# A change to a kernel

A Trainium2 kernel in raw Bass. Each change is traced through the code before it is run; then its result is given, and at the end why.

## The inputs

From the reference program:

~~~python
D_MODEL = 1024
BATCH = 1
SEQ = 1024
DEPTH = 1
MIX_WIDTH = D_MODEL
RWKV_WIDTH = MIX_WIDTH // 2
RWKV_HEAD_DIM = 64
RWKV_HEADS = RWKV_WIDTH // RWKV_HEAD_DIM
RWKV_DECAY_LORA = 64
RWKV_AAA_LORA = 64
RWKV_GATE_LORA = 128
RWKV_GN_EPS = 64e-5
GLA_WIDTH = MIX_WIDTH - RWKV_WIDTH
GLA_HEADS = 4
GLA_DV = GLA_WIDTH // GLA_HEADS
GLA_DK = GLA_DV // 2
GLA_KEY_WIDTH = GLA_HEADS * GLA_DK
GLA_GATE_LORA = 16
GLA_GATE_TEMP = 16.0
GLA_CHUNK = 64
CONV_WIDTH = 3
PLE_DIM = 256
D_FF = -(-8 * D_MODEL // (3 * 256)) * 256
NORM_EPS = 1e-6
RWKV_SPLITS = (RWKV_WIDTH, 2 * RWKV_WIDTH, 3 * RWKV_WIDTH,
               3 * RWKV_WIDTH + 2 * RWKV_DECAY_LORA,
               3 * RWKV_WIDTH + 2 * RWKV_DECAY_LORA + RWKV_AAA_LORA)
RWKV_IN_WIDTH = RWKV_SPLITS[-1] + RWKV_GATE_LORA
GLA_SPLITS = (2 * GLA_KEY_WIDTH + GLA_WIDTH, 2 * GLA_KEY_WIDTH + 2 * GLA_WIDTH)
GLA_IN_WIDTH = GLA_SPLITS[-1] + 2 * GLA_GATE_LORA
IN_WIDTH = RWKV_IN_WIDTH + GLA_IN_WIDTH
GRID_W = 64
def setup_inputs(seed=0):
    out = dict(first_inputs(seed))
    for name, value in second_inputs(seed + 1).items():
        if name != "x":
            out[name + "_2"] = value
    return out
def setup_inputs(seed=0):
    import zlib
    import numpy as np
    out = dict(_drawn_inputs(seed))
    spreads = {}
    factors = {'rwkv_ln_b': 5.857,
     'gla_a_up': 3.0,
     'ple_gate_b': 8.0,
     'ctx_2': 6.264,
     'c_ctx_2': 3.003,
     'b_ada_2': 3.407,
     'norm1_g_2': 8.0,
     'norm2_g_2': 22.074,
     'dw_bias_2': 36.919,
     'conv_ln_g_2': 51.803,
     'conv_ln_b_2': 47.371,
     'rpb_2': 25.1,
     'final_g_2': 21.769}
    for name, (base, spread) in spreads.items():
        noise = np.random.default_rng([zlib.crc32(name.encode()), seed]).standard_normal(out[name].shape)
        drawn = base * np.exp(spread * noise) if base else spread * noise
        out[name] = __import__('jax').numpy.asarray(drawn.astype(out[name].dtype))
    for name, factor in factors.items():
        out[name] = (out[name] * factor).astype(out[name].dtype)
    return out
~~~

## The kernel

This version passes the check below. Parts that the changes do not touch are left out, as marked.

~~~python
import math
from contextlib import ExitStack
import numpy as np
import concourse.bass as bass
from concourse import mybir
F32 = mybir.dt.float32
F32R = mybir.dt.float32r
ALU = mybir.AluOpType
ACTF = mybir.ActivationFunctionType
AX = mybir.AxisListType
PART = 128
TOK = 1024
HALF = 512
D = 1024
DC = D // PART
CH = 64
NBLK = TOK // PART
RW = 512
RPAIR = 4
LANES = 2 * RPAIR
LEVELS = 6
NSUB = 16
# ... lines 23 to 37 left out
def constants():
    c = {}
    f = np.float32
    c["ident"] = np.eye(PART, dtype=f)
    t = np.arange(PART)
    same = (t[:, None] // CH) == (t[None, :] // CH)
    s, q = t[:, None], t[None, :]
    c["tri"] = np.concatenate([DECAY * np.where(same, inc.astype(f) - 0.5, 0) for inc in (s <= q, s >= q)], 1).astype(f)
    tt = np.arange(CH)
    g, gm = np.zeros((2, CH, GSLOT, CH), f), np.zeros((2, CH, GLEV * CH + 1), f)
    for d in range(2):
        pos = tt if d == 0 else CH - 1 - tt
        ps, pq = pos[:, None], pos[None, :]
        for lev in range(GLEV):
            w = 2 ** lev
            mid = (pq // (2 * w)) * 2 * w + w
            g[d, :, lev + 1] = np.where(pq >= mid, (ps >= mid) & (ps <= pq), (ps > pq) & (ps < mid))
# ... lines 55 to 59 left out
    c["gsum"] = np.tile(g.transpose(1, 0, 2, 3).reshape(CH, -1), (2, 1))
    c["gla_mask"] = np.tile(gm.transpose(1, 0, 2).reshape(CH, -1), (2, 1))
    m = np.zeros((CH, 2, 2, CH), f)
    m[:, 0, 0] = tt[:, None] < tt[None, :]
    m[:, 0, 1] = tt[:, None] <= tt[None, :]
    m[:, 1, 0] = tt[:, None] > tt[None, :]
    m[:, 1, 1] = tt[:, None] >= tt[None, :]
    c["gram_mask"] = np.tile(m.reshape(CH, -1), (2, 1))
    lm = np.zeros((CH, LEVELS, 2, CH), f)
    for d in range(2):
        pos = tt if d == 0 else CH - 1 - tt
        for lev in range(LEVELS):
            w = 2 ** lev
            blk = pos // (2 * w)
# ... lines 74 to 80 stand in the diff
    c["head_sel"] = np.stack([t < CH, t >= CH], 1).astype(f)
    n = 16
    inv = (np.float32(10000.0) ** (-np.arange(n, dtype=f) / n)).astype(f)
    tok = np.arange(TOK)
    ch = np.arange(64)
    p = np.where((ch < 32)[:, None], (tok // GRID)[None, :], (tok % GRID)[None, :]).astype(f)
    ang = (p * inv[ch % n][:, None]).astype(f)
    sign = np.where((ch % 32) < 16, -1.0, 1.0).astype(f)[:, None]
    c["rope_cos"] = np.tile(np.cos(ang), (2, 1)).astype(f)
    c["rope_sin"] = np.tile(np.sin(ang) * sign, (2, 1)).astype(f)
    c["swap"] = (s == (q ^ 16)).astype(f)
    cs = np.clip(np.arange(GRID) - WIN_C // 2, 0, GRID - WIN_C)
    inside = (np.arange(GRID)[None, :] >= cs[:, None]) & (np.arange(GRID)[None, :] < cs[:, None] + WIN_C)
    c["col_mask"] = np.tile(np.where(inside, 0.0, NEG).astype(f), (2, 1))
# ... lines 95 to 98 left out
        self.sem, self.step, self.n, self.at = nc.alloc_semaphore(name), step, 0, {}
    def one(self, *name):
        self.n += 1
        if name:
            self.at[name] = self.n
        return self.sem, self.step
# ... lines 105 to 113 left out
class Engine(Count):
    def __init__(self, nc, name, eng):
        super().__init__(nc, name, 1)
        self.queue, self.e, self.seen = eng, Mute(), {}
    def wait_ge(self, *marks):
        for counter, n in marks:
            if counter.real and n > self.seen.get(counter, 0):
                self.seen[counter] = n
                self.e.wait_ge(counter.sem, n * counter.step)
# ... lines 123 to 141 left out
        self.rows, self.at, self.n = [], {}, 0
    def add(self, name, ap2d):
        self.at[name] = self.n
# ... lines 145 to 150 left out
class Kernel:
    def __init__(self, nc, ins, out):
        self.nc, self.i, self.out = nc, ins, out
        self.counters = []
        self.pe = self.engine("pe", nc.tensor)
        self.act = self.engine("act", nc.scalar)
        self.dve = self.engine("dve", nc.vector)
        self.pool = self.engine("pool", nc.gpsimd)
        self.sp = self.engine("sp", nc.sync)
        self.engines = (self.pe, self.act, self.dve, self.pool, self.sp)
        self.t_misc, self.t_h, self.t_st, self.t_in = (self.transfer(n) for n in ("t_misc", "t_h", "t_st", "t_in"))
        self.t_n, self.t_z, self.t_keep = (self.transfer(n) for n in ("t_n", "t_z", "t_keep"))
# ... lines 163 to 169 stand in the diff
        self.t_d = [self.transfer(f"t_d{n}") for n in range(2)]
        self.t_out = [self.transfer(f"t_out{n}") for n in range(2)]
        self.ps = nc.alloc_psum_tensor("ps", [PART, 8, HALF], F32)
        self.room, self.made, self.also = 0, 0, {}
        self.dram = {}
        for n, shape in (("h", (NBLK, PART, D)), ("rows", (4, D)), ("la", (NBLK, PART, 512)), ("sg", (2, NBLK + 1, PART, RW)), ("lo", (3, PART, TOK)),
                         ("nd", (2, LANES, 2, CH * CH + CH)), ("zd", (2, 8, 4, 2, 2, 16, 16)), ("v", (PART, 4, TOK)), ("y_gla", (PART, 4, TOK)),
                         ("rpb", (HEADS, RPB_R, GRID, PART))):
            self.dram[n] = nc.dram_tensor(f"{n}_dram", shape, F32, kind="Internal").ap()
    def engine(self, name, queue):
# ... lines 180 to 182 left out
    def transfer(self, name):
        t = Count(self.nc, name, 16)
        self.counters.append(t)
        return t
    def sb(self, name, shape, dt=F32):
        n = 4
        for s in shape[1:]:
            n *= s
        self.made += 1
        t = self.nc.alloc_sbuf_tensor_at(f"{name}_{self.made}", shape, dt, offset=self.base + self.room)
        self.room += -(-n // 32) * 32
        assert self.base + self.room <= self.nc.sbuf_usable_end, (name, self.room)
        return t
    def meet(self, me, name, *more):
        me.at["end", name] = me.n
        if more:
            self.also[name] = more
        me.wait_ge(*(other["end", name] for other in self.engines), *self.also.get(name, ()))
    def col(self, name, k=0, rows=PART):
        at = self.cols_at[name] + k
# ... lines 203 to 221 left out
        i, sb = self.i, self.sb
# ... lines 223 to 246 left out
        self.rows = sb("rows", [PART, self.nt, PART])
# ... lines 248 to 250 left out
    def plan_block1(self):
        sb = self.sb
# ... lines 253 to 307 left out
        put = self.put
# ... lines 309 to 312 left out
        self.r_alo, self.r_aup = put(144.0625, "r_alo", [CH, TOK]), put(148.0625, "r_aup", [CH, RW])
        self.r_hsel, self.r_omka, self.eye = put(151, "r_hsel", [PART, 2]), put(151.0625, "r_omka", [PART, 4]), put(150.5, "eye", [PART, CH])
        self.bb, self.kk = put(152, "r_bb", [PART, 4, TOK]), put(168, "r_kk", [PART, 4, TOK])
        self.r_wlo, self.r_sglo, self.r_inv = put(152, "r_wlo", [PART, TOK]), put(160, "r_sglo", [PART, TOK]), put(164, "r_inv", [PART, TOK])
        self.r_w0, self.r_sg, self.r_wup = put(96, "r_w0", [PART, 2, RW]), [put(100 + 4 * k, "r_sg", [PART, 2, RW]) for k in range(2)], put(108, "r_wup", [PART, RW])
        self.r_kw = [put(100 + 4 * k, "r_wide", [PART, TOK]) for k in range(2)]
        self.r_t = [put(at, "r_t", [PART, TOK]) for at in (96, 108, 96, 196)]
        self.mod_rows = put(148.0625, "mod_rows", [DC, 4 * PART])
        self.VT = put(96, "s_VT", [PART, NSUB, 4, CH])
        self.room = self.r0 + 112 * 1024
# ... lines 323 to 339 stand in the diff
        self.r_hsel2, self.r_v = put(122.5, "r_hsel", [PART, 2]), put(168, "r_v", [PART, 4, TOK])
        self.r_sq, self.r_wide = [put(at, "r_sq", [PART, TOK]) for at in (124, 128)], [put(at, "r_wide", [PART, TOK]) for at in (112, 136)]
    def split_ring(self, name):
        return [[self.sb(name + part, [PART, D], F32 if part == "r" else F32R) for k in range(2)] for part in "rhl"]
    def put(self, kb, name, shape, dt=F32):
        self.room = self.r0 + int(1024 * kb)
        return self.sb(name, shape, dt)
    def plan_tail(self):
        put, wide, rows = self.put, [PART, DC, TOK], [PART, NBLK, D]
# ... lines 349 to 473 left out
        sp, w = self.sp, blocks[j]
# ... lines 475 to 480 left out
        sp, w = self.sp, blocks[j]
# ... lines 482 to 492 left out
    def third_low_dve(self, tag, ring, blocks, j):
        dve, n = self.dve, blocks[j].shape[0] // PART * blocks[j].shape[1]
        dve.wait_ge(self.act[tag, "wh", j])
        dve.e.tensor_tensor(ring[2][j % 3][:, 0:n], ring[0][j % 3][:, 0:n], ring[1][j % 2][:, 0:n].bitcast(F32), ALU.subtract) \
# ... lines 497 to 503 left out
    def split_low(self, eng, tag, ring, blocks, j):
        n = blocks[j].shape[0] // PART * blocks[j].shape[1]
        eng.wait_ge(self.act[tag, "wh", j])
        if j >= 2:
            eng.wait_ge(self.pe[tag, j - 2])
        eng.e.tensor_tensor(ring[2][j % 2][:, 0:n], ring[0][j % 2][:, 0:n], ring[1][j % 2][:, 0:n].bitcast(F32), ALU.subtract) \
            .then_inc(*eng.one(tag, "wl", j))
# ... lines 511 to 566 left out
    def token_sums_pe(self, src, sel, col, nb, *name, bank=4):
        pe = self.pe
        for t in range(nb):
            mm = pe.e.matmul(self.ps[:, bank, col + 2 * t:col + 2 * t + 2], src[:, blk(t)], sel, start=True, stop=True)
        mm.then_inc(*pe.one(*name))
    def setup_sp(self):
        sp = self.sp
        sp.e.dma_start(self.ident[:], self.i["k_ident"]).then_inc(*self.t_misc.one("ident"))
        sp.wait_ge(self.dve["zeroed"])
        for at, k, src in self.columns.rows:
            sp.e.dma_start(self.rows[at % PART:at % PART + k, at // PART, 0:src.shape[1]], src).then_inc(*self.t_misc.one("rows"))
        self.meet(sp, "setup")
    def setup_pe(self):
        pe = self.pe
        pe.wait_ge(self.t_misc["rows"])
# ... lines 582 to 616 left out
        dve, at = self.dve, self.cols_at["norm_mix_pre"]
# ... lines 618 to 632 left out
    def gla_in_sp(self):
        sp, i, blocks = self.sp, self.i, self.gla_blocks()
# ... lines 635 to 641 left out
        for d in range(2):
            sp.e.dma_start(self.g_aup[16 * d:16 * d + 16, 256 * d:256 * d + 256], i["gla_a_up"][0, d]).then_inc(*self.t_misc.one())
            sp.e.dma_start(self.g_ab[:, 256 * d:256 * d + 256], i["gla_a_b"][0, d:d + 1, :].to_broadcast([PART, 256])) \
                .then_inc(*self.t_misc.one("g_ab"))
# ... lines 646 to 656 left out
        sp.e.dma_start(self.dram["la"].rearrange("n p c -> p n c"), self.g_la[:]).then_inc(*self.t_misc.one("la"))
        self.meet(sp, "gla_in", self.t_misc["la"], self.t_h["rpb"])
    def gla_in_pe(self):
        pe, blocks = self.pe, self.gla_blocks()
        def decays(t):
            pe.wait_ge(self.dve["alo"], self.t_misc["g_ab"], self.act["x_inv"])
# ... lines 663 to 666 left out
        after = {(j, 1): (lambda t=j - 2: decays(t)) for j in range(2, 6)}
        after[0, 1] = lambda: self.over_pe("x", NBLK, self.x_w[0][:].rearrange("p a b -> p (a b)"))
# ... lines 669 to 675 left out
        act, at, blocks = self.act, self.cols_at, self.gla_blocks()
# ... lines 677 to 711 left out
    def gla_in_dve(self):
# ... lines 713 to 726 left out
        for j in range(13):
# ... lines 728 to 738 left out
            elif j < 9:
                dve.c.tensor_scalar(o[:], z[:, 0:TOK], self.col("conv", n), None, ALU.mult).then_inc(*dve.one())
                dve.c.scalar_tensor_tensor(out=o[:], in0=z[:, 1:TOK + 1], scalar=self.col("conv", n + 8), in1=o[:], op0=ALU.mult, op1=ALU.add) \
                    .then_inc(*dve.one())
                dve.c.scalar_tensor_tensor(out=o[:], in0=z[:, 2:TOK + 2], scalar=self.col("conv", n + 16), in1=o[:], op0=ALU.mult, op1=ALU.add) \
# ... lines 744 to 746 left out
            for t in (2 * j - 4, 2 * j - 3) if 2 <= j < 6 else ():
                dve.wait_ge(self.pe["g_la", t], self.t_misc["g_ab"])
# ... lines 749 to 752 left out
            if j == 8:
                for n in range(2):
                    h = slice(4 * n, 4 * n + 4)
                    dve.wait_ge(self.act["ln", n])
                    dve.c.tensor_tensor(la[:, h], la[:, h], lb[:, h], ALU.subtract).then_inc(*dve.one("la", n))
# ... lines 758 to 761 left out
    def gla_scan_sp(self):
        sp, i, la = self.sp, self.i, self.dram["la"]
        sp.e.dma_start(self.g_eye[:], i["k_stack_eye"]).then_inc(*self.t_misc.one())
        sp.e.dma_start(self.gsum_raw[:], i["k_gsum"]).then_inc(*self.t_misc.one())
        sp.e.dma_start(self.gmask[:].rearrange("p a c -> p (a c)"), i["k_gla_mask"]).then_inc(*self.t_misc.one("gmask"))
# ... lines 767 to 779 left out
        at = self.gla_chunk(u)[d] * CH
# ... lines 781 to 797 left out
    def gla_scan_pe(self):
# ... lines 799 to 807 left out
        pe.wait_ge(act["gsum"], act["g_VT", 3], dve["g_VT", 7], self.t_misc["gmask"])
# ... lines 809 to 862 left out
    def gla_scan_act(self):
        pe, act, dve, ps = self.pe, self.act, self.dve, self.ps
        L = [slice(0, 2), slice(2, 4)]
        self.gla_high_act(0)
        act.wait_ge(self.t_misc["gmask"])
# ... lines 868 to 909 left out
    def gla_scan_dve(self):
        pe, act, dve, ps = self.pe, self.act, self.dve, self.ps
        L = [slice(0, 2), slice(2, 4)]
# ... lines 913 to 916 left out
        dve.wait_ge(act["gsum"], self.t_misc["gmask"])
# ... lines 918 to 927 left out
        for u in range(-2, NSUB):
# ... lines 929 to 940 left out
            if 0 <= u < NSUB - 1:
                S = self.g_S[(u + 1) % 2][:].rearrange("p (d l) v -> p d (l v)", d=2)
# ... lines 943 to 970 left out
    def gla_out_dve(self):
        dve = self.dve
        self.rsqrt_dve("go", 64, [self.pe["go_sums", 3]], ALU.mult, 1.0 / PART, ALU.add, 1e-6)
        for h in range(4):
# ... lines 975 to 979 left out
            dve.c.scalar_tensor_tensor(out=two(y), in0=two(y), scalar=self.col("gla_norm"), in1=self.ps[:, 6:8, :], op0=ALU.mult, op1=ALU.mult) \
# ... lines 981 to 991 left out
    def rwkv_dst(self, j):
        if j >= 3:
            return self.rkv[:, j + 1 if j < 7 else (j - 7) % 4, :], self.col("mu", (j + 1) % 12 if j < 11 else j - 11), PART
        return ((self.r_wlo[:], self.col("mu", 12), PART), (self.r_alo[:], self.col("mu_a", 0, CH), CH),
                (self.r_sglo[:], self.col("mu_g"), PART))[j]
    def rwkv_in_sp(self):
        sp, i, blocks, sg = self.sp, self.i, self.rwkv_blocks(), self.dram["sg"]
# ... lines 999 to 1002 left out
        for dst, src in ((self.r_hsel[:], i["k_head_sel"]), (self.r_aup[:], i["rwkv_a_up"][0]), (self.eye[:], i["k_stack_eye"])):
            sp.e.dma_start(dst, src).then_inc(*self.t_misc.one())
        for d in range(2):
            sp.e.dma_start(self.r_wup[CH * d:CH * d + CH, :], i["rwkv_w_up"][0, d]).then_inc(*self.t_misc.one())
            sp.e.dma_start(self.r_w0[:, d, :], i["rwkv_w0"][0, d:d + 1, :].to_broadcast([PART, RW])).then_inc(*self.t_misc.one("r_small"))
        def store(job):
            if job and job[0] == "sg":
                n = job[1]
                sp.wait_ge(self.act["sg", n])
                sp.e.dma_start(sg[0, n], self.r_sg[n % 2][:, 0]).then_inc(*self.t_r[n].one())
                sp.e.dma_start(sg[1, NBLK - 1 - n], self.r_sg[n % 2][:, 1]).then_inc(*self.t_r[n].one("sg", n))
        for j in range(15):
            store(self.RJOBS.get((j, 0)))
# ... lines 1016 to 1020 left out
            store(self.RJOBS.get((j, 1)))
# ... lines 1022 to 1026 left out
        for t, n in ((self.tri[:].rearrange("p a b -> p (a b)"), i["k_tri"]), (self.gram_mask[:].rearrange("p a b c -> p (a b c)"), i["k_gram_mask"]),
                     (self.lev_mask[:].rearrange("p a b c -> p (a b c)"), i["k_lev_mask"][:, 4 * 2 * CH:])):
            sp.e.dma_start(t, n).then_inc(*self.t_misc.one())
# ... lines 1030 to 1032 left out
        sp.e.dma_start(self.eye16[:].rearrange("p d b c -> p (d b c)"), i["k_eye16"]).then_inc(*self.t_misc.one("r_const"))
# ... lines 1034 to 1037 left out
    def rwkv_job_pe(self, kind, n):
        pe, act, dve, ps = self.pe, self.act, self.dve, self.ps
        if kind == "sg":
            pe.wait_ge(self.t_misc["r_small"], act["r_wlo"], dve["sg", n - 1] if n else act["xr_inv"])
# ... lines 1042 to 1060 left out
        else:
            pe.wait_ge(dve["r_sh", 7 + n], act["VT", n - 1] if n else act["av", 2])
            for b in range(NSUB):
                for H in H01:
                    tr = pe.e.matmul(ps[H, 6 + b // 8, (b % 8) * CH:(b % 8 + 1) * CH], self.rkv[H, n, b * CH:(b + 1) * CH], self.eye[H, :], start=True, stop=True)
            tr.then_inc(*pe.one("VT", n))
    def rwkv_in_pe(self):
        blocks, after = self.rwkv_blocks(), {}
# ... lines 1069 to 1080 left out
        self.pe.wait_ge(self.t_misc["r_const"], self.act["av", 3])
# ... lines 1082 to 1088 left out
    def rwkv_job_act(self, kind, n):
# ... lines 1090 to 1093 left out
        elif kind == "av":
# ... lines 1095 to 1099 left out
            act.e.activation(two(self.bb[:, n, :]), self.ps[:, 6:8, :], ACTF.Sigmoid, bias=self.col("rwkv_a0", n)).then_inc(*act.one("av", n))
            act.wait_ge(act["av", n])
            act.e.activation(self.r_t[n][:], self.bb[:, n, :], ACTF.Identity, scale=self.col("rwkv_k_a", n), bias=self.r_omka[:, n:n + 1]) \
# ... lines 1103 to 1110 left out
    def rwkv_in_act(self):
# ... lines 1112 to 1117 left out
        for j in range(15):
# ... lines 1119 to 1129 left out
            elif 4 <= j < 8:
                c = j - 4
                act.wait_ge(dve["r_sh", 3 + c])
                act.e.activation(self.kk[:, c, :], self.rkv[:, 4 + c, :], ACTF.Square, scale=self.col("rwkv_k_k", c)).then_inc(*act.one("kk_sq", c))
# ... lines 1134 to 1139 left out
    def rwkv_job_dve(self, kind, n):
# ... lines 1141 to 1151 left out
        elif kind == "over":
            dve.wait_ge(pe["kk%d" % n, "over"])
            dve.c.scalar_tensor_tensor(out=two(self.kk[:, n, :]), in0=two(self.rkv[:, 4 + n, :]), scalar=self.col("rwkv_k_k", n), in1=self.ps[:, 6:8, :],
# ... lines 1155 to 1170 left out
    def rwkv_in_dve(self):
# ... lines 1172 to 1179 left out
        for j in range(15):
# ... lines 1181 to 1191 left out
            dve.c.scalar_tensor_tensor(out=s[0:rows], in0=s[0:rows], scalar=0.5, in1=z[0:rows, 1:TOK + 1], op0=ALU.mult, op1=ALU.subtract) \
# ... lines 1193 to 1208 left out
        self.ada_gain_dve()
        dve.wait_ge(self.pe["mod_rows"])
        dve.e.tensor_copy(self.mod_rows[:], self.ps[0:DC, 5, :]).then_inc(*dve.one("mod_rows"))
        self.meet(dve, "rwkv_in")
    def rwkv_zero_pool(self):
        pool = self.pool
        pool.wait_ge(self.pe["r", 14])
        for x in (self.ZZ[0][:], self.ZZ[1][:], self.B[:, 0:4, :]):
            pool.e.memset(x, 0.0).then_inc(*pool.one())
    def blocks_there(self, eng, counter, n, xs):
# ... lines 1219 to 1230 stand in the diff
    def rwkv_scan_sp(self):
        sp, sg, pe, dve = self.sp, self.dram["sg"], self.pe, self.dve
        nd, zd = self.dram["nd"], self.dram["zd"]
# ... lines 1234 to 1256 stand in the diff
                         (self.r_sglo2[:], self.dram["lo"][2])):
            sp.e.dma_start(dst, src).then_inc(*self.t_misc.one("ro"))
        sp.e.dma_start(self.r_v[:], self.dram["v"]).then_inc(*self.t_keep.one("v_back"))
        self.meet(sp, "rwkv_scan", self.t_misc["ro"], self.t_keep["v_back"])
    def hb(self, d, b, at=0):
        return self.ps[:, 4 * d + b, at:at + 256].rearrange("p (l t) -> p l t", t=CH)
    def fb(self, d, b):
        return self.ps[:, 4 * d + b, :].rearrange("p (l t) -> p l t", t=PART)
    def heads_pe(self, d, b, wide, at, terms, *name):
        pe = self.pe
# ... lines 1267 to 1279 left out
    def right_sides_pe(self, u):
        pe, act, dve = self.pe, self.act, self.dve
        tok = [w[0] // CH for w in self.gla_where(u // 2, u % 2)]
        S, AR, MM = self.S[u % 2], self.AR[u % 3], self.MM[u % 3]
        for d in range(2):
            pe.wait_ge(dve["scaled", u, d], self.pool["zero"])
# ... lines 1286 to 1291 left out
    def rwkv_scan_pe(self):
        pe, act, dve, ps = self.pe, self.act, self.dve, self.ps
        for u in range(-2, NSUB):
            n, m = u + 2, u + 1
            sums = u % 2 == 0 and (u + 4) // 2 < NBLK
            if u >= 0:
                tok = [w[0] // CH for w in self.gla_where(u // 2, u % 2)]
                S, XT, AR, BKT, MM, NM = self.S[u % 2], self.XT[u % 2], self.AR[u % 3], self.BKT[u % 3], self.MM[u % 3], self.NM[u % 3]
                v = lambda l, H: self.VT[H, tok[l // 4], l % 4, :]
            if n < NSUB:
                AR_n = self.AR[n % 3]
                for w, name in ((0, "gb"), (1, "gk")):
                    for d in range(2):
# ... lines 1305 to 1307 left out
                        elif u == -1:
                            pe.wait_ge(act["BKT", 0, d])
# ... lines 1310 to 1314 left out
            if u == NSUB - 1:
                pe.wait_ge(self.t_misc["ro"])
                self.rwkv_bonus_pe(0, 0)
                pe.wait_ge(act["U", u, 0], act["U", u, 1])
            elif u >= 0:
                for d in range(2):
# ... lines 1321 to 1327 left out
                    self.heads_pe(d, 3, CH, 0, ((lambda l, H: BKT[H, l, 1, :], v), (lambda l, H: BKT[H, l, 0, :], lambda l, H: self.U[H, l, :])), "ss", u, d)
# ... lines 1329 to 1332 left out
            if n < NSUB:
                for d in range(2):
                    pe.wait_ge(dve["nm", n, d])
                    for x in range(4):
                        for w in range(2):
                            for H in H01:
                                tr = pe.e.matmul(ps[H, 4 * d, x * PART + w * CH:x * PART + (w + 1) * CH], self.BK[H, 4 * d + x, w, :], self.eye[H, :],
                                                 start=True, stop=True)
                    tr.then_inc(*pe.one("tr", n, d))
            if sums:
                pe.wait_ge(dve["S", u, 1] if u >= 0 else act["Ei", 0, 1])
                self.cum_pe((u + 4) // 2)
            if 0 <= m < NSUB:
# ... lines 1346 to 1352 stand in the diff
                    else:
                        pe.wait_ge(dve["xt", u, d])
                    self.heads_pe(d, 0, CH, 0, ((lambda l, H: NM_m[H, l, 0, :], lambda l, H: ZZ[H, l % 4, l // 4, 0, :]),), "p4", m, d)
                for d in range(2):
                    pe.wait_ge(dve["t4", m, d])
                    if n < NSUB:
                        pe.wait_ge(dve["mm", n, d])
                    for x in range(4):
                        for H in H01:
# ... lines 1362 to 1365 left out
                for d in range(2):
                    pe.wait_ge(dve["zz", m, d])
                    self.heads_pe(d, 0, CH, 0, ((lambda l, H: NM_m[H, l, 0, :], lambda l, H: ZZ2[H, l, 0, :]),), "p5", m, d)
                for d in range(2):
                    pe.wait_ge(dve["t5", m, d])
                    self.heads_pe(d, 1, CH, 0, ((lambda l, H: self.T[H, l, :], lambda l, H: ZZ2[H, l, 1, :]),), "l5", m, d)
        self.meet(pe, "rwkv_scan")
    def exps_act(self, t):
        act, pe, dve, ps = self.act, self.pe, self.dve, self.ps
        L = [slice(0, 4), slice(4, 8)]
        for d in range(2):
            cum = ps[:, 4 * d + 3, :].rearrange("p (l s t) -> p l s t", l=4, s=2)
            inc, edge, end = (slice(1, CH + 1), slice(0, CH))[d], (slice(0, 1), slice(CH, CH + 1))[d], (slice(CH - 1, CH), slice(0, 1))[d]
# ... lines 1379 to 1382 left out
            act.e.activation(self.Eb[:, L[d], :, edge], cum[:, :, :, end], ACTF.Exp, scale=-1.0).then_inc(*act.one())
            act.e.activation(self.En[:, L[d]], cum, ACTF.Exp, scale=-1.0).then_inc(*act.one("Ei", t, d))
    def rwkv_scan_act(self):
        pe, act, dve, ps = self.pe, self.act, self.dve, self.ps
        L = [slice(0, 4), slice(4, 8)]
        for u in range(-2, NSUB):
# ... lines 1389 to 1399 left out
                    act.e.activation(self.B[:, 0:4, tok:tok + CH], self.hb(d, 2), ACTF.Copy).then_inc(*act.one("y", u, d))
            if u + 2 < NSUB:
                for d in range(2):
                    act.wait_ge(pe["tr", u + 2, d])
                    act.e.activation(self.BKT[(u + 2) % 3][:, L[d]].rearrange("p l w c -> p l (w c)"), self.fb(d, 0), ACTF.Copy) \
                        .then_inc(*act.one("BKT", u + 2, d))
            if u % 2 == 0 and (u + 4) // 2 < NBLK:
                self.exps_act((u + 4) // 2)
        self.meet(act, "rwkv_scan")
# ... lines 1409 to 1443 stand in the diff
        rkv = self.rkv
        dve.e.memset(self.last[:], 1.0).then_inc(*dve.one())
        dve.wait_ge(self.t_misc["r_const"])
        for d in range(2):
            dve.at["scaled", 0, d] = dve.n
        def both(x, y):
            return bass.AP(tensor=x.tensor, offset=x.offset, ap=[x.ap[0], [y.offset - x.offset, 2]] + list(x.ap[1:]))
        def products(n):
            t, AR, BK, F = n // 2, self.AR[n % 3], self.BK, self.F[n % 3]
# ... lines 1453 to 1459 left out
            end = both(self.Eb[:, L[0], s, CH:CH + 1], self.Eb[:, L[1], s_b, 0:1])
# ... lines 1461 to 1465 left out
            dve.c.tensor_tensor(lanes(F[:]), lanes(self.last[:]), end, ALU.mult).then_inc(*dve.one())
# ... lines 1467 to 1470 left out
            dve.c.tensor_copy(lanes(self.last[:]), end).then_inc(*dve.one("pr", n))
        products(0)
        for u in range(-2, NSUB):
# ... lines 1474 to 1500 left out
            if 0 <= m < NSUB:
                for d in range(2):
                    dve.wait_ge(pe["p4", m, d])
                    dve.e.tensor_tensor(self.T[:, L[d]], self.hb(d, 0), rep(self.lev_mask[:, 0, d], 4), ALU.mult).then_inc(*dve.one("t4", m, d))
            if 0 <= m < NSUB:
                for d in range(2):
                    dve.wait_ge(pe["l4", m, d])
                    dve.e.tensor_tensor(self.ZZ2[:, L[d]], self.ZZ[m % 2][:, :, d],
                                        self.fb(d, 1).rearrange("p l (w c) -> p l w c", w=2), ALU.subtract).then_inc(*dve.one("zz", m, d))
# ... lines 1510 to 1523 stand in the diff
        sp.e.dma_start(self.B[:, 4:8, :], self.dram["y_gla"]).then_inc(*self.t_in.one("y_gla_back"))
        self.chunks_sp("o", self.o_w, "w_out")
        sp.wait_ge(self.pe["ro_sums", 3])
        self.row_sp(self.n_post, self.i["norm_mix_post"], self.t_b[0], "n_post")
        sp.wait_ge(self.pe["ro_bonus", 3])
        for t in range(NBLK):
            sp.e.dma_start(self.H[:, t, :], self.i["x"].rearrange("b (n p) c -> n p (b c)", p=PART)[t]).then_inc(*self.t_r[t].one("x", t))
        self.meet(sp, "rwkv_out", self.t_in["y_gla_back"])
    def chunks_sp(self, tag, dst, name, *free):
# ... lines 1533 to 1538 left out
    def low_in_place(self, eng, low, x, high, *name):
        eng.e.tensor_tensor(low, x, high.bitcast(F32), ALU.subtract).then_inc(*eng.one(*name))
# ... lines 1541 to 1548 left out
    def rwkv_out_pe(self):
# ... lines 1550 to 1595 left out
        pe.at["end", "rwkv_out"] = pe.n
        pe.wait_ge(dve["ro_m", 2])
    def rwkv_out_act(self):
# ... lines 1599 to 1614 left out
        def part(c):
# ... lines 1616 to 1636 left out
        part(0)
        part(1)
        part(2)
        part(3)
# ... lines 1641 to 1652 left out
    def rwkv_rk_dve(self, c):
        self.dve.e.scalar_tensor_tensor(out=self.rkv[:, c, :], in0=self.rkv[:, c, :], scalar=self.col("rwkv_r_k", c), in1=self.rkv[:, 4 + c, :],
                                        op0=ALU.mult, op1=ALU.mult).then_inc(*self.dve.one("ro_rk", c))
    def rwkv_out_dve(self):
# ... lines 1657 to 1677 left out
        def normed(c, base):
            y = self.B[:, c, :]
            dve.wait_ge(pe["ro_over", c])
            dve.c.scalar_tensor_tensor(out=two(y), in0=two(y), scalar=self.col("rwkv_ln_w", c), in1=ps[:, base:base + 2, :], op0=ALU.mult, op1=ALU.mult) \
                .then_inc(*dve.one("ro_m", c))
        def gated(c, base):
            y = self.B[:, c, :]
            dve.c.scalar_tensor_tensor(out=y, in0=y, scalar=self.col("rwkv_ln_b", c), in1=self.rkv[:, 8 + c, :], op0=ALU.add, op1=ALU.add) \
# ... lines 1686 to 1714 left out
    def square_act(self, tag, t, col, x, junk):
        act, c = self.act, slice(col + t, col + t + 1)
# ... lines 1717 to 1719 left out
    def inverse_dve(self, tag, t, col):
        dve = self.dve
        v, y, z = (self.st[:, k, col + t:col + t + 1] for k in range(3))
# ... lines 1723 to 1755 left out
        sp, i = self.sp, self.i
# ... lines 1757 to 1822 left out
    def mlp_sp(self, tag, f, nblk, ups, down, first, rows=lambda: None):
        sp, pe = self.sp, self.pe
# ... lines 1825 to 1830 left out
        sp.wait_ge(pe[first, "early"])
        load_up(0)
        sp.wait_ge(pe[first, NBLK - 1])
# ... lines 1834 to 1846 left out
    def part_dve(self, low, x, high, *name):
        self.dve.e.tensor_tensor(low, x, high.bitcast(F32), ALU.subtract).then_inc(*self.dve.one(*name))
    def mlp_pe(self, tag, f, nblk, nb, x, read, turn, ready, between=lambda: None):
        pe, act, dve, ps = self.pe, self.act, self.dve, self.ps
        def ups(g, order):
# ... lines 1852 to 1854 left out
            for b, h in order:
                pair = b if nb == 2 else s
                back = g - 1 if nb == 2 else g - 2
                if h == 0:
                    pe.wait_ge(read(back, b) if back >= 0 else dve[{"f": "n1", "m": "n7"}[tag], "h", NBLK - 2 + pair])
                if g < 2:
                    pe.wait_ge(*ready(h))
                for k in range(DC):
                    col = slice(b * D + k * PART, b * D + (k + 1) * PART)
                    for m, (w, v) in enumerate(((uh, 0), (uh, 1), (ul, 0))):
                        mm = pe.e.matmul(ps[:, 2 * pair + h, :], w[:, col], x[h][v][:, k, :], start=(k == 0 and m == 0), stop=(k == DC - 1 and m == 2))
# ... lines 1866 to 1886 left out
        if nb == 2:
            first, following = ups(0, [(0, 0), (1, 0), (0, 1), (1, 1)]), None
            run(first, 48)
            turn()
            run(first, 48)
        else:
            first, following = ups(0, plain), ups(1, plain)
            run(first, 24)
            run(following, 24)
            turn()
            run(first, 24)
# ... lines 1898 to 2004 left out
    def ple_sp(self):
        sp, i, pe = self.sp, self.i, self.pe
        sp.wait_ge(pe["f", "up", self.LAST, 1])
        sp.e.dma_start(self.p_row[:], i["p"].rearrange("a b (n p) c -> p (a b n) c", p=PART)).then_inc(*self.t_in.one("p"))
        sp.e.dma_start(self.pj[:], i["ple_proj"][0].rearrange("(c p) n -> p c n", p=PART)).then_inc(*self.t_misc.one("pj"))
# ... lines 2010 to 2071 left out
    def ple_act(self):
        act, pe, dve = self.act, self.pe, self.dve
        act.wait_ge(self.t_misc["pj"], dve["f", "hl", self.LAST])
# ... lines 2075 to 2208 left out
        dve, at = self.dve, self.cols_at
# ... lines 2210 to 2216 left out
    def mixers2_sp(self):
        sp, i, pe, act, dve = self.sp, self.i, self.pe, self.act, self.dve
        blocks = self.in2_blocks()
        sp.e.dma_start(self.crow[:], i["ctx_2"].rearrange("a (n p) c -> p (a n) c", p=PART)).then_inc(*self.t_in.one("ctx"))
        sp.e.dma_start(self.swap[:], i["k_swap"]).then_inc(*self.t_misc.one("swap"))
        for j in range(2, 20):
            self.split_load_sp("u", self.cw, blocks, j, self.pool if j == 2 else self.dve)
            if j == 15:
                sp.wait_ge(pe["VV", 3])
                sp.e.dma_start(self.rope[0][:], i["k_rope_cos"]).then_inc(*self.t_misc.one())
                sp.e.dma_start(self.rope[1][:], i["k_rope_sin"]).then_inc(*self.t_misc.one("rope"))
        sp.wait_ge(dve["ln_sum"])
        sp.e.dma_start(self.cmask[:], i["k_col_mask"]).then_inc(*self.t_misc.one())
        sp.e.dma_start(self.aeye[:], i["k_stack_eye"]).then_inc(*self.t_misc.one("a_const"))
        for h in range(HEADS):
            src = bass.AP(tensor=self.dram["rpb"].tensor, offset=h * RPB_R * GRID * PART + GRID - 1,
# ... lines 2233 to 2267 left out
    def swap_pe(self, c, src, base, *ready):
        pe = self.pe
        pe.wait_ge(self.t_misc["swap"], *ready)
# ... lines 2271 to 2296 left out
        after = {(j, 0): (lambda j=j: self.context_product_pe(j)) for j in range(8, 16)}
        after[0, 0] = lambda: self.hx_turn_pe(NBLK - 2)
        after[1, 0] = lambda: self.hx_turn_pe(NBLK - 1)
        after[1, 1] = self.context_pe
        for n in range(4):
            after[9 + n, 1] = lambda n=n: self.values_turn_pe(n)
        after[13, 1] = lambda: self.swap_pe(4, self.kr[:, 0, :], 6, act["u", 12], act["VV", 3])
        after[15, 1] = lambda: self.swap_pe(5, self.kr[:, 1, :], 6, act["u", 13], dve["rope", 4])
# ... lines 2305 to 2371 left out
    def norm_out_act(self):
        act, dve = self.act, self.dve
        for c in range(4):
            act.wait_ge(dve["conv", c])
            act.e.activation(self.Yc[:, c, :], self.Yc[:, c, :], ACTF.Silu, scale=self.col("conv_ln_g_2", c), bias=self.col("conv_ln_b_2", c)) \
# ... lines 2377 to 2384 left out
    def mixers2_dve(self):
# ... lines 2386 to 2403 left out
        def conv():
            for n in range(4):
                o, x = self.Yc[:, n, :], self.cp[:, n, :]
                dve.c.tensor_scalar(o, x[:, 0:TOK], self.col("dw", n), self.col("dw_bias_2", n), ALU.mult, ALU.add).then_inc(*dve.one())
                yield
                for w in range(1, TAPS):
                    dve.c.scalar_tensor_tensor(out=o, in0=x[:, w:w + TOK], scalar=self.col("dw", n + 4 * w), in1=o, op0=ALU.mult, op1=ALU.add) \
                        .then_inc(*dve.one())
                    yield
        def rope(c, base):
            src, dst = (self.q[:, c, :], self.qr[:, c, :]) if c < 4 else (self.kr[:, c - 4, :], self.kr[:, c - 4, :])
            dve.wait_ge(pe["rope", c], self.t_misc["rope"])
# ... lines 2416 to 2483 left out
        sp = self.sp
        self.meet(sp, "attention")
    def attention_pe(self):
# ... lines 2487 to 2528 left out
        pe.wait_ge(self.t_misc["a_const"])
# ... lines 2530 to 2580 left out
    def attention_dve(self):
        pe, act, dve, ps = self.pe, self.act, self.dve, self.ps
        dve.wait_ge(self.t_misc["a_const"])
# ... lines 2584 to 2624 left out
        sp, i = self.sp, self.i
# ... lines 2626 to 2773 left out
        sp, out = self.sp, self.out.rearrange("b (n p) c -> n p (b c)", p=PART)
# ... lines 2775 to 2778 left out
def kernel(**inputs):
# ... lines 2780 to 2782 left out
    given = {name: np.ascontiguousarray(a) for name, a in inputs.items()}
# ... lines 2784 to 2796 left out
~~~

## The check

Each version is built for the chip and then run in the instruction-level simulator with its race detector on. The run must end, and the outputs must be finite and agree with the reference within bounds. A version can fail by a data race, a semaphore race, a deadlock, NaN or inf, wrong values, a read of memory that it has not written, or a refusal by the build. The simulator fills memory that was never written with NaN and refuses most reads of bytes that still belong to an earlier tile. The race detector takes semaphore waits and drains, with what follows from them, as order. Queue order serves between TensorE's matmuls and transposes, except in the row-tile case below; on another engine it does not order a compute instruction's write after an earlier compute instruction's read, whatever the distance. It also counts as data races, when nothing orders them, two engines on one PSUM bank and 32-partition quadrant, reads included; two matmuls from different row tiles of one tiling mode into one bank and quadrant; and two Pool instructions in which different Q7 cores both read or both write the same 16 partitions, the cores being counted from each operand's start partition. A wait on an engine's compute instruction covers its earlier compute instructions. Most reads of SBUF or PSUM bytes last written under another tensor's name are refused, padding included.

## Change 1, to the kernel above

~~~diff
--- before.py
+++ after.py
@@ -74,7 +74,7 @@
             late = (pos % (2 * w)) >= w
             lm[:, lev, d] = (blk[:, None] == blk[None, :]) & late[:, None] & ~late[None, :]
     c["lev_mask"] = np.tile(lm.reshape(CH, -1), (2, 1))
-    c["eye16"] = np.tile(np.eye(16, dtype=f).reshape(1, 1, 256), (32, 2, 1)).reshape(32, 512)
+    c["eye16"] = np.tile(np.eye(16, dtype=f).reshape(1, 1, 256), (64, 2, 1)).reshape(64, 512)
     c["stack_eye"] = np.tile(np.eye(CH, dtype=f), (2, 1))
     hb = (t[:, None] // CH) == (t[None, :] // CH)
     c["head_ones"] = hb.astype(f)
@@ -163,7 +163,7 @@
         self.t_k, self.t_r = ([self.transfer(f"{n}{k}") for k in range(8)] for n in ("t_k", "t_r"))
         self.t_b = [self.transfer(f"t_b{k}") for k in range(4)]
         self.t_lat = [self.transfer(f"t_lat{k}") for k in range(2)]
-        self.t_zb, self.t_nb = self.transfer("t_zb"), self.transfer("t_nb")
+        self.t_zb, self.t_nb, self.t_zi = self.transfer("t_zb"), self.transfer("t_nb"), self.transfer("t_zi")
         self.t_x = [self.transfer(f"t_x{k}") for k in range(3)]
         self.t_a = [self.transfer(f"t_a{k}") for k in range(4)]
         self.t_w = [self.transfer(f"t_w{n}") for n in range(2)]
@@ -323,17 +323,19 @@
         self.tri, self.gram_mask, self.lev_mask = sb("tri", [PART, 2, PART]), sb("gram_mask", [PART, 2, 2, CH]), sb("lev_mask", [PART, 2, 2, CH])
         self.sig = sb("sig", [PART, 2, RW])
         self.En, self.Eb = sb("s_En", [PART, LANES, 2, CH]), sb("s_Eb", [PART, LANES, 2, CH + 1])
-        self.eye16, self.N16 = sb("eye16", [32, 2, 16, 16]), sb("s_N16", [32, 2, 16, 16])
+        self.eye16, N16 = sb("eye16", [64, 2, 16, 16]), sb("s_N16", [64, 2, 16, 16])
+        self.N16 = [N16[32 * k:32 * k + 32] for k in range(2)]
         self.XT, self.S = ([sb(n, [PART, LANES, CH]) for k in range(2)] for n in ("s_XT", "s_S"))
         self.T, self.Rn, self.U = (sb(n, [PART, LANES, CH]) for n in ("s_T", "s_Rn", "s_U"))
-        self.tmp16 = put(150, "s_tmp16", [32, 128])
+        self.tmp16 = put(150, "s_tmp16", [64, 128])
         self.room = self.r0 + 150 * 1024 + 800
         self.F, self.last = [sb("s_F", [PART, LANES, 1]) for k in range(3)], sb("s_last", [PART, LANES, 1])
         self.room = self.r0 + 32 * 1024
         self.AR, self.MM = ([sb(n, [PART, LANES, 2, CH]) for k in range(3)] for n in ("s_AR", "s_MM"))
         self.ZZ = [sb("s_ZZ", [PART, 4, 2, 2, CH]) for k in range(2)]
         self.room = self.r0 + 184 * 1024
-        self.BKT, self.ZZ2, self.Z16 = [sb("s_BKT", [PART, LANES, 2, CH]) for k in range(3)], sb("s_ZZ2", [PART, LANES, 2, CH]), sb("s_Z16", [32, 2, 2, 16, 16])
+        self.BKT, self.ZZ2, Z16 = [sb("s_BKT", [PART, LANES, 2, CH]) for k in range(3)], sb("s_ZZ2", [PART, LANES, 2, CH]), sb("s_Z16", [64, 2, 2, 16, 16])
+        self.Z16 = [Z16[32 * k:32 * k + 32] for k in range(2)]
         self.room = self.r0 + 16 * 1024
         self.NM, self.BK = [sb("s_NM", [PART, LANES, 2, CH]) for k in range(3)], sb("s_BK", [PART, LANES, 2, CH])
         self.r_sglo2, self.r_gup, self.r_hones = put(116, "r_sglo", [PART, TOK]), put(120, "r_gup", [PART, RW]), put(122, "r_hones", [PART, PART])
@@ -1219,12 +1221,14 @@
         nd = self.dram["nd"][n % 2]
         for x in xs:
             for d in range(2):
-                eng.e.dma_start(self.N16[8 * x:8 * x + 8, d], bass.AP(tensor=nd.tensor, offset=nd[4 * d + x].offset, ap=[[16 * CH + 16, 8], [CH, 16], [1, 16]])) \
+                eng.e.dma_start(self.N16[n % 2][8 * x:8 * x + 8, d], bass.AP(tensor=nd.tensor, offset=nd[4 * d + x].offset, ap=[[16 * CH + 16, 8], [CH, 16], [1, 16]])) \
                     .then_inc(*counter.one("in", n))
     def inverse_back(self, eng, counter, n, ks):
         zd = self.dram["zd"]
         if n >= 2:
             eng.wait_ge(self.pe["l4", n - 2, 1], self.dve["zz", n - 2, 1])
+        if n:
+            eng.wait_ge(self.pe["p4", n - 1, 0])
         for k in ks:
             eng.e.dma_start(self.ZZ[n % 2][16 * k:16 * k + 16, :, :, :, 16 * (k % 4):16 * (k % 4) + 16].rearrange("i x d w c -> i (x d w) c"),
                             zd[n % 2, k].rearrange("x d w i c -> i (x d w) c")).then_inc(*counter.one("in", n))
@@ -1234,23 +1238,28 @@
         def sig(t):
             sp.wait_ge(pe["cum", t - 1, 1])
             sp.e.dma_start(self.sig[:], sg[:, t].rearrange("d p c -> p d c")).then_inc(*self.t_in.one("sig", t))
+        def store(n):
+            sp.wait_ge(self.pool["x16", n])
+            sp.e.dma_start(zd[n % 2].rearrange("k x d w i c -> x k (d w i c)"), self.Z16[n % 2].rearrange("p d w i c -> p (d w i c)")) \
+                .then_inc(*self.t_z.one("out", n))
+        def back(n):
+            sp.wait_ge(self.t_z["out", n])
+            self.inverse_back(sp, self.t_zi, n, range(0, 8, 2))
         sig(1)
         for n in range(NSUB):
+            if n:
+                store(n - 1)
             sp.wait_ge(dve["nm", n, 1])
             for H in range(2):
                 sp.e.dma_start(nd[n % 2, :, H, 0:CH * CH].rearrange("l (p c) -> p l c", c=CH), self.NM[n % 3][H01[H], :, 0, :]).then_inc(*self.t_n.one("out", n))
             if n:
-                sp.wait_ge(self.t_z["out", n - 1], self.pool["zero"])
-                self.inverse_back(sp, self.t_z, n - 1, range(0, 8, 2))
+                back(n - 1)
             sp.wait_ge(self.t_n["out", n])
-            self.blocks_there(sp, self.t_n, n, range(0, 2))
+            self.blocks_there(sp, self.t_nb, n, range(0, 4))
             if n % 2 and (n + 3) // 2 < NBLK:
                 sig((n + 3) // 2)
-            sp.wait_ge(dve["x16", n])
-            sp.e.dma_start(zd[n % 2].rearrange("k x d w i c -> x k (d w i c)"), self.Z16[:].rearrange("p d w i c -> p (d w i c)")) \
-                .then_inc(*self.t_z.one("out", n))
-        sp.wait_ge(self.t_z["out", NSUB - 1])
-        self.inverse_back(sp, self.t_z, NSUB - 1, range(0, 8, 2))
+        store(NSUB - 1)
+        back(NSUB - 1)
         i = self.i
         sp.wait_ge(dve["pr", NSUB - 1])
         for dst, src in ((self.r_hones[:], i["k_head_ones"]), (self.r_hsel2[:], i["k_head_sel"]), (self.r_gup[:], i["rwkv_g_up"][0]),
@@ -1346,7 +1355,7 @@
                 self.right_sides_pe(m)
             if 0 <= m < NSUB:
                 NM_m, ZZ, ZZ2 = self.NM[m % 3], self.ZZ[m % 2], self.ZZ2
-                pe.wait_ge(self.t_z["in", m], self.t_zb["in", m])
+                pe.wait_ge(self.t_zi["in", m], self.t_zb["in", m])
                 for d in range(2):
                     if n < NSUB:
                         pe.wait_ge(act["BKT", n, d])
@@ -1409,35 +1418,31 @@
     def rwkv_scan_pool(self):
         pool = self.pool
         pool.e.memset(self.S[0][:], 0.0).then_inc(*pool.one("zero"))
-        for n in range(NSUB + 1):
-            if n:
-                pool.wait_ge(self.t_z["out", n - 1], pool["zero"])
-                self.inverse_back(pool, self.t_zb, n - 1, range(1, 8, 2))
-            if n < NSUB:
-                pool.wait_ge(self.t_misc["r_const"])
-                pool.e.tensor_copy(self.Z16[:, :, 1], self.eye16[:]).then_inc(*pool.one("one", n))
-                pool.wait_ge(self.t_n["out", n])
-                self.blocks_there(pool, self.t_nb, n, range(2, 4))
+        pool.wait_ge(self.t_misc["r_const"])
+        for n in range(NSUB):
+            if n >= 2:
+                pool.wait_ge(self.t_z["out", n - 2])
+            pool.c.tensor_copy(self.Z16[n % 2][:, :, 1], self.eye16[32 * (n % 2):32 * (n % 2) + 32]).then_inc(*pool.one("one", n))
+            self.substitute_pool(n)
+            pool.wait_ge(self.t_z["out", n], pool["zero"])
+            self.inverse_back(pool, self.t_zb, n, range(1, 8, 2))
         self.meet(self.pool, "rwkv_scan")
-    def substitute_dve(self, n, first, end):
-        dve = self.dve
-        if first == 0:
-            dve.wait_ge(self.pool["one", n])
-            dve.wait_ge(self.t_n["in", n], self.t_nb["in", n])
-        N, Z = self.N16[:, 0], self.Z16[:, 0, 1]
+    def substitute_pool(self, n):
+        pool, at = self.pool, 32 * (n % 2)
+        pool.wait_ge(self.t_nb["in", n])
+        N, Z = self.N16[n % 2][:, 0], self.Z16[n % 2][:, 0, 1]
         def both(x, second, first, rest):
             return bass.AP(tensor=x.tensor, offset=x.offset + first, ap=[x.ap[0], [second - first, 2]] + rest)
-        for s in range(first, end):
+        for s in range(15):
             p, q, k = 15 - s, s, 15 - s
             zn, nn = 512, 256
-            part = self.tmp16[:, 0:2 * k * (s + 1)].rearrange("p (d i c) -> p d i c", d=2, i=k)
+            part = self.tmp16[at:at + 32, 0:2 * k * (s + 1)].rearrange("p (d i c) -> p d i c", d=2, i=k)
             rows = both(Z, zn + (q + 1) * 16, p, [[16, k], [1, s + 1]])
             pivot = both(Z, zn + q * 16, p * 16 + p, [[0, k], [1, s + 1]])
             col = both(N, nn + (q + 1) * 16 + q, p, [[16, k], [0, s + 1]])
-            dve.c.tensor_tensor(part, col, pivot, ALU.mult).then_inc(*dve.one())
-            dve.c.tensor_tensor(rows, rows, part, ALU.subtract).then_inc(*dve.one())
-        if end == 15:
-            dve.c.tensor_copy(self.Z16[:, :, 0], self.Z16[:, :, 1].rearrange("p d i c -> p d c i")).then_inc(*dve.one("x16", n))
+            pool.c.tensor_tensor(part, col, pivot, ALU.mult).then_inc(*pool.one())
+            pool.c.tensor_tensor(rows, rows, part, ALU.subtract).then_inc(*pool.one())
+        pool.c.tensor_copy(self.Z16[n % 2][:, :, 0], self.Z16[n % 2][:, :, 1].rearrange("p d i c -> p d c i")).then_inc(*pool.one("x16", n))
     def rwkv_scan_dve(self):
         pe, act, dve, ps = self.pe, self.act, self.dve, self.ps
         L = [slice(0, 4), slice(4, 8)]
@@ -1510,14 +1515,10 @@
                 for d in range(2):
                     dve.wait_ge(pe["p5", m, d])
                     dve.e.tensor_tensor(self.T[:, L[d]], self.hb(d, 0), rep(self.lev_mask[:, 1, d], 4), ALU.mult).then_inc(*dve.one("t5", m, d))
-            if n < NSUB:
-                self.substitute_dve(n, 0, 4)
             if 0 <= m < NSUB:
                 for d in range(2):
                     dve.wait_ge(pe["l5", m, d])
                     dve.e.tensor_tensor(self.XT[m % 2][:, L[d]], self.ZZ2[:, L[d], 1], self.hb(d, 1), ALU.subtract).then_inc(*dve.one("xt", m, d))
-            if n < NSUB:
-                self.substitute_dve(n, 4, 15)
         self.meet(dve, "rwkv_scan")
     def rwkv_out_sp(self):
         sp = self.sp
~~~

### Trace

1. Hunks in order.
 - `eye16` constant: 64 rows instead of 32.
 - New transfer semaphore `t_zi`.
 - Plan: `eye16`, `N16`, `Z16` and `tmp16` get 64 partitions. `N16[k]` and `Z16[k]` become the views 32k..32k+31. Bytes per partition stay the same.
 - `blocks_there` writes `N16[n % 2]`. `inverse_back` gains a wait on `pe["p4", n-1, 0]`.
 - SP scan: `store(n-1)` leads each trip, `back(n-1)` counts on `t_zi`, and all four block groups go to `t_nb`. The explicit `pool["zero"]` wait is gone.
 - PE waits on `t_zi` instead of `t_z`.
 - The 16x16 substitution moves from DVE to Pool. DVE loses its waits on `one`, `t_n in` and `t_nb in`.

2. Space and overlays. From 112 KiB: tri to 113, gram_mask to 114, lev_mask to 115, sig to 119, En to 123, Eb to 127.0625, eye16 to 129.0625, N16 to 131.0625, XT to 135.0625. `sb` multiplies `shape[1:]` only, so no offset moves. `Z16` is at 200..204 KiB, after BKT (184..196) and ZZ2 (..200). `tmp16` is at 150..150.5 KiB, and `eye` begins at 150.5. `r_aup` and `mod_rows` end at 150.0625, so 64 bytes overlap `tmp16`. That use belongs to `rwkv_in`, whose DVE part closes with `self.meet(dve, "rwkv_in")`. Each meet needs an `end` mark from every engine, Pool included. Pool's own meet call is not printed.

3. Operands on Pool. For n=1 the copy reads `eye16[32:64]` and writes `Z16[1][:, :, 1]`, and both start at partition 32. `tmp16[at:at + 32]`, `N16[1]` and `Z16[1]` start there too. All are SBUF fp32, so the lack of a PSUM port on GpSimd does not matter. In `both`, `x.offset` carries the partition start, `x.ap[0]` is kept, and the d steps are 512 for Z and 256 for N, matching [2,2,16,16] and [2,16,16]. At s=0: k=15, part is 2x15x1. At s=14: k=1, part is 2x1x15, 30 of 128 elements. At s=7: 2x8x8=128, which fits exactly.

4. Do different Q7 cores meet on one group of partitions? Counting from the start partition, core 0 takes 32..47 at n=1, while the 128-partition memset of `S[0]` gave those to core 2. The Trainium skill's GPSIMD reference says consecutive Pool instructions are no barrier between cores, so a completion wait is needed. Every new compute instruction is issued through `pool.c`, the form DVE uses for dependent in-place chains. Its definition is left out. Read as waiting for the engine's latest instruction, it orders memset to copy, mult to subtract, and x16 of n=0 to the copy of n=1.

5. First data. SP n=0: waits `nm 0`, stores `nd[0]` with two DMAs, waits `t_n out 0`, then issues 8 block DMAs into `N16[0]`, rows 8x..8x+7 for x=0..3 and both d. All 32 rows are written, and the last raises `t_nb` to 128. Pool waits `t_nb in 0` before the first mult. `Z16[0][:, :, 1]` comes from the copy and `[:, :, 0]` from the x16 copy, so `store(0)` reads only written bytes. The `eye16` load covers 64 rows, and Pool waits `r_const`.

6. Reuse of `N16[n % 2]`, trip 5: `blocks_there(5)` writes `N16[1]`, read by Pool at n=3. SP already passed `store(4)`, which waits `pool["x16", 4]`, later than every read of n=3. `nd[1]` is rewritten in trip 5; its readers raised `t_nb in 3`, awaited by Pool before x16 3. Ordered.

7. Reuse of `Z16`: at n Pool waits `t_z["out", n - 2]` and has in fact waited it at the end of trip n-2. n=0 and n=1 use fresh halves.

8. Reuse of `zd[n % 2]`: `store(n)` overwrites what both halves of `inverse_back(n-2)` read. Pool never waits for its own `t_zb` DMAs; is anything ordering them? `inverse_back(n-1)` on Pool waits `pe["p4", n-2, 0]`, which follows the PE wait on `t_zi["in", n-2]` and `t_zb["in", n-2]`. Then come x16 n and `store(n)`. At n=2 this is p4 0, so both reads have landed. The new wait supplies the order.

9. `ZZ`. Overwrite at n waits `l4 n-2, 1` and `zz n-2, 1`, the last readers of the buffer. For the zeroing, SP dropped `pool["zero"]`; however `store(0)` waits x16 0, a later mark of the same Pool counter, covering both ZZ memsets. Pool keeps its own wait on `zero`.

10. Semaphore values.
 - `t_zi` and `t_zb`: 4 DMAs per trip each. Those of n+1 are issued only after p4 n, hence after PE met its wait for n.
 - `t_z`: one per trip. `store(n+1)` needs x16 n+1, after Pool waited out n, and SP waited it in `back(n)`.
 - `t_nb`: trip n+1 follows x16 n, after Pool's wait.
 - `t_n` now carries only `out`, waited by SP every trip.

11. Waits taken from DVE. `t_n["in", n]` had also told DVE that the nd store finished reading `NM[n % 3]`. DVE writes NM of n+3 at u=n+1. At u=n it waited `p4 n+1`, which needs `t_zi["in", n+1]`, issued by SP after `t_n out n+1`. For n=0: NM 3 is written at u=1, after p4 1. Still ordered.

12. End of SP scan. x16 15 no longer implies DVE's xt 14. The following loads hit 116..122.5 KiB (sig and En) and `r_v` at 168..184 (`kk`). T (139.0625 up) and lev_mask are outside. En and kk feed `products`, and SP waits `dve["pr", NSUB - 1]`; sig was consumed by cum before that. No new conflict appears in the printed lines.

13. Deadlock. u=-1: DVE makes nm 1 before it waits p4 0. SP n=1 runs store(0) (x16 0 needs only trip 0 blocks), nm 1, back(0), and PE then passes p4 0. Middle: back(m) needs p4 m-1 from PE u=m-2, whose inputs are back(m-1) on SP and Pool, both earlier. Pool's trip m needs `store(m)`, which precedes SP's wait for nm m+1. Last: store(15), back(15) need x16 15 and p4 14 (u=13), then PE u=14 runs p4 15. `sig(2)` in trip 1 needs cum 1 from u=-2. No cycle.

14. Weighing. The riskiest new access is `store(n)` over `zd[n % 2]` against Pool's unawaited reads, closed by `eng.wait_ge(self.pe["p4", n - 1, 0])`. Next is the Pool work on partitions 32..63, resting on `pool.c`. No fault is found, so the forecast is a pass, with residual doubt over the unprinted `c` and Pool's meet.

Verdict before the run: it passes the check (chance of passing: 84 in 100).

### Result

The version passed the check. It also gave the right result on a Trainium2 chip.

## Why change 1 passed

A near version failed with a semaphore race:

~~~text
SemaphoreRace: Pool (I-29679) increments semaphore 134:t_zb from 64 to 80 and is not ordered after PE (I-5075)'s wait for it >= 64, which can be met by Pool (I-29609) (incremented it to 16), Pool (I-29610) (incremented it to 32), Pool (I-29611) (incremented it to 48), Pool (I-29612) (incremented it to 64) and also by Pool (I-29610) (incremented it to 32), Pool (I-29611) (incremented it to 48), Pool (I-29612) (incremented it to 64) and this update: on hardware the wait may pass after either.
~~~

From that version to this one:

~~~diff
--- before.py
+++ after.py
@@ -1228,4 +1228,6 @@
         if n >= 2:
             eng.wait_ge(self.pe["l4", n - 2, 1], self.dve["zz", n - 2, 1])
+        if n:
+            eng.wait_ge(self.pe["p4", n - 1, 0])
         for k in ks:
             eng.e.dma_start(self.ZZ[n % 2][16 * k:16 * k + 16, :, :, :, 16 * (k % 4):16 * (k % 4) + 16].rearrange("i x d w c -> i (x d w) c"),
~~~

The easiest place to break was the count on `t_zb`. In each trip the change makes Pool run the substitution, wait `self.t_z["out", n]` and issue four `inverse_back` DMAs, worth 64. The PE waits `self.t_zi["in", m], self.t_zb["in", m]`. Without the `p4` wait nothing in that chain needs the PE to have met its wait for trip 0. `store(1)` and `back(0)` do not ask for it, and the `l4`/`zz` waits begin at `n >= 2`. So trip 1 could add to `t_zb` while the PE still waited for 64.

The near run reports this. Pool's update from 64 to 80 is the first DMA of trip 1, unordered after the PE's wait for 64. The message's rule is that such a wait may be met by different increments. The DMA page of the Trainium skill gives the hardware ground: a later DMA's early engine completions can fill an earlier count.

The differing lines, `if n:` and `eng.wait_ge(self.pe["p4", n - 1, 0])`, close it. Mark `p4 0` comes after the PE's wait for both counters, so every later increment is ordered. `t_zi` on SP gets the same protection. The wait also gives `store(n)` over `zd[n % 2]` an order after Pool's read for trip n-2.

The trace in hindsight. The forecast was right. Step 10 decided it: the DMAs of n+1 on `t_zi` and `t_zb` are "issued only after p4 n, hence after PE met its wait".

Step 3, "the d steps are 512 for Z and 256 for N", is false. `both` steps by `second - first`, so at s=0 `rows` steps 512+16-15=513, `pivot` 512-255=257 and `col` 256+16-15=257; 512 and 256 are only the distances between the two directions' blocks.

Step 12, "loads hit 116..122.5 KiB", omits `r_hsel2`, 8 bytes from 122.5, still inside En.

Step 8, "The new wait supplies the order", and step 14, which ranks the `zd` reuse as riskiest and closed by that wait, do not name the semaphore count. What the near run failed on, and what the line closes, is the semaphore count. Steps 2, 4 and 13 leaned on left-out lines (Pool's meet, `pool.c`, the place of `nm`); the pass settles these for the simulator, and the chip result was right.

To carry over. When a producer of counted DMAs moves to a queue that no longer follows the consumer, check that each trip's first increment is ordered after the consumer's wait for the previous trip, or after the increments which that wait counted, not only that the buffers are free.
